# Transformer layer with two gated FFNs, sparse, gated linear and cross attention

A Trainium2 kernel in Tile, and a series of changes to it. Each change is traced through the code, then its result is given.

The kernel runs one layer over 256 rows as two row tiles of 128: a half-step gated FFN, a mixing block of sparse softmax attention and gated linear attention, cross-attention to a memory, and a second half-step FFN. The sync queue loads fp32 weights into the numbered `raw` places; ScalarE and VectorE split them into high and low parts, and TensorE accumulates three products per block in PSUM. `strassen` forms two output column blocks over two of the groups with seven products in place of eight, and `proj` handles single column blocks. Work such as transposes, scores and states is queued with `later` and traced inside a matmul stream by `tick`, which, over four groups, `proj` calls 8 times and `strassen` 15 times. Tile orders all engines by the tracked reads and writes of each tile, and `in_turn` keeps the weight loads, casts and subtractions in code order.

## The inputs

The reference program's inputs, by name, type and shape:

~~~text
x: float32 [1, 256, 2048]
mem: float32 [1, 256, 2048]
ffn1_norm: float32 [1, 2048]
ffn1_w_gate: float32 [1, 2048, 5632]
ffn1_w_up: float32 [1, 2048, 5632]
ffn1_w_down: float32 [1, 5632, 2048]
mix_norm: float32 [1, 2048]
w_in: float32 [1, 2048, 6160]
attn_q_norm: float32 [1, 128]
attn_k_norm: float32 [1, 128]
gla_w_gate2: float32 [1, 16, 512]
gla_b_gate2: float32 [1, 512]
gla_out_norm: float32 [1, 256]
w_out: float32 [1, 2048, 2048]
xattn_norm: float32 [1, 2048]
mem_norm: float32 [1, 2048]
xattn_w_q: float32 [1, 2048, 512]
xattn_w_k: float32 [1, 2048, 512]
xattn_w_v: float32 [1, 2048, 512]
xattn_q_norm: float32 [1, 128]
xattn_k_norm: float32 [1, 128]
xattn_w_o: float32 [1, 512, 2048]
ffn2_norm: float32 [1, 2048]
ffn2_w_gate: float32 [1, 2048, 5632]
ffn2_w_up: float32 [1, 2048, 5632]
ffn2_w_down: float32 [1, 5632, 2048]
~~~

## The kernel

This version passes the check below.

~~~python
from contextlib import ExitStack
import concourse.bass as bass
import concourse.tile as tile
from concourse import mybir
from concourse.masks import make_identity
from concourse._compat import with_exitstack
F32 = mybir.dt.float32
F32R = mybir.dt.float32r
U32 = mybir.dt.uint32
AF = mybir.ActivationFunctionType
ALU = mybir.AluOpType
AX = mybir.AxisListType
PSUM = bass.MemoryType.PSUM
P = 128
S = 256
TT = S // P
D = 2048
NC = D // 512
FF = 5632
NF = FF // 512
EPS = 1e-6
NEG = 1e30
HD = 128
CH = 64
WPRI = 200
WARM = 10
WB = 4
G0 = 2
MEM0 = 1
MEMC = 2
MEMS = 3
PR0 = 2
PR1 = 17
VA = 17
XK = 7
MEML = 3
SCD = 1
SCI = 1
ROPE = 8
XPRI = 170
UB = 20
MRAW = 2
MB = 16
SB = 6
WRAW = 3
FRAW = 3
FWB = 3
PARTS = ((0, 1, 2, 3), (4, 5, 6, 7), (8, 9, 10))
@with_exitstack
def layer_kernel(ctx: ExitStack, tc: tile.TileContext, A: dict, out: bass.AP):
    nc = tc.nc
    V, SC, G, PE, SY = nc.vector, nc.scalar, nc.gpsimd, nc.tensor, nc.sync
    con = ctx.enter_context(tc.tile_pool(name="con", bufs=1))
    wp = ctx.enter_context(tc.tile_pool(name="wp", bufs=1))
    sp = ctx.enter_context(tc.tile_pool(name="sp", bufs=SB))
    st = ctx.enter_context(tc.tile_pool(name="st", bufs=16))
    pa = ctx.enter_context(tc.tile_pool(name="pa", bufs=4, space=PSUM))
    pm = ctx.enter_context(tc.tile_pool(name="pm", bufs=4, space=PSUM))
    phase = {}
    places = list(range(WRAW))
    def open_phase(name, half_step):
        phase.update(half_step=half_step, pool=tc.alloc_tile_pool(name=name, bufs=1, reuse_waits="tile"))
        for tag in ("wh", "wl"):
            if half_step:
                FT(tag, FWB, [P, 4, 512], F32R, tag)
            else:
                FT(tag, WB, [P, 2, 512], F32R, tag)
        if half_step:
            phase["side"] = phase["pool"]
            for i in range(WRAW, WRAW + FRAW):
                FT(f"raw{i}", 1, [P, 4, 512], F32, "raw")
                places.append(i)
            FT("h", 8, [P, 4, S], F32, "h")
    def open_side(name):
        phase["side"] = tc.alloc_tile_pool(name=name, bufs=1, reuse_waits="tile")
    def close_side():
        phase["side"].release()
        places[:] = [i for i in places if i < WRAW]
    def raw_tile(place, shape):
        pool = wp if place < WRAW else phase["side"]
        return pool.tile(shape, F32, tag=f"raw{place}", name="raw", bufs=1)
    def close_phase():
        places[:] = [i for i in places if i < WRAW]
        phase["pool"].release()
    def U(shape, dt, name):
        return phase["pool"].tile(shape, dt, tag="u", name=name, bufs=UB)
    def FT(tag, bufs, shape, dt, name):
        return phase["pool"].tile(shape, dt, tag=tag, name=name, bufs=bufs)
    def W2(shape, name, dt=F32):
        return sp.tile(shape, dt, tag="w", name=name)
    def ST(n, name):
        return st.tile([P, n], F32, tag="st", name=name)
    def PM(shape, name):
        return pm.tile(shape, F32, tag="ps", name=name)
    pend = []
    def later(n, fn):
        pend.append([n, fn])
    def tick():
        due = []
        for e in pend:
            e[0] -= 1
            if e[0] <= 0:
                due.append(e)
        for e in due:
            pend.remove(e)
            e[1]()
    issued = {}
    def in_turn(key, ins):
        if key in issued:
            tc.add_manual_dep(ins.ins, issued[key], mybir.DependencyInfo(
                mybir.DependencyClass.NoSync, mybir.DependencyReason.DATA), reason="weights in turn")
        issued[key] = ins.ins.name
    gain = con.tile([P, 82], F32, name="gain")
    xload, wload = [], []
    open_phase("half1", True)
    with tc.high_priority(100000):
        SY.dma_start(gain, A["gains"])
        for i, (W, g) in enumerate((("gate", 0), ("up", 0), ("gate", 1))):
            raw = raw_tile(i, [P, 4, 512])
            wload.append(raw)
            step = 2 if i else 1
            if i != 1:
                xr = FT("h", 8, [P, 4, S], F32, "xr")
                xload.append(xr)
            for k in range(0, 4, step):
                if i != 1:
                    SY.dma_start(xr[:, k:k + step], A["xT"][g, :, k:k + step])
                SY.dma_start(raw[:, k:k + step], A[f"ffn1_w_{W}"][0, g, :, k:k + step])
    xs = [con.tile([P, TT, 512], F32, name=f"x{c}") for c in range(NC)]
    def load(W, c, g):
        place = places.pop(0)
        if wload:
            return wload.pop(0), place
        with tc.high_priority(WPRI):
            raw = raw_tile(place, list(W.shape[-3:]))
            in_turn("load", SY.dma_start(raw, W[c, g]))
        return raw, place
    def split(wh, wl, src):
        return SC.copy(wh, src), V.tensor_sub(wl, src, wh.bitcast(F32))
    def wsplit(wh, wl, src):
        for key, ins in zip(("cast", "sub"), split(wh, wl, src)):
            in_turn(key, ins)
    def wgroup(W, c, g, fine=None, step=None):
        raw, place = load(W, c, g)
        places.append(place)
        n = W.shape[-1]
        kn = W.shape[-2]
        whole = phase["half_step"]
        m = kn if whole else kn // 2
        for h in range(1 if whole else 2):
            with tc.high_priority(WPRI):
                wh, wl = (FT(x, FWB if whole else WB, [P, m, n], F32R, x) for x in ("wh", "wl"))
                for i in range(0, m, step or m):
                    d = slice(i, i + (step or m))
                    if fine:
                        fine(m * h + i)
                    wsplit(wh[:, d], wl[:, d], raw[:, m * h + d.start:m * h + d.stop])
            ks = [(kn * g + m * h + kk, wh[:, kk], wl[:, kk]) for kk in range(m)]
            for i in range(0, m, kn // 2):
                yield ks[i:i + kn // 2]
    def mm3(acc, lhs, half, first, last, ts=range(TT), seeded=False):
        for t in ts:
            for i, (k, wh, wl) in enumerate(half):
                lh, ll = lhs(k, t)
                PE.matmul(acc[t], lh, wh, start=first and i == 0, stop=False, skip_group_check=seeded)
                PE.matmul(acc[t], lh, wl, start=False, stop=False, skip_group_check=seeded)
                PE.matmul(acc[t], ll, wh, start=False, stop=last and i == len(half) - 1, skip_group_check=seeded)
    def whole(acc, lhs, group, last):
        for i, j in ((0, 0), (1, 0), (0, 1)):
            for t in range(TT):
                for n, w in enumerate(group):
                    PE.matmul(acc[t], lhs(w[0], t)[i], w[1 + j], start=False,
                              stop=last and j == 1 and n == len(group) - 1, skip_group_check=True)
            if i or j:
                tick()
    def new_sums():
        return tuple(phase["side"].tile([P, 2, 4, S], F32R, tag=n, name=n, bufs=1) for n in ("sh", "sl"))
    def sums_of(ga, gb):
        t0, t1 = slice(0, P), slice(P, S)
        sums = new_sums()
        if phase["half_step"]:
            fa, fb = (FT("h", 8, [P, 4, S], F32, n) for n in ("fa", "fb"))
        else:
            fa, fb = (raw_tile(i, [P, 4, S]) for i in (WRAW, WRAW + 1))
        for f, (h, l) in ((fa, ga), (fb, gb)):
            V.tensor_add(f, h.bitcast(F32), l.bitcast(F32))
        V.tensor_sub(fb[:, :, t1], fa[:, :, t1], fb[:, :, t1])
        V.tensor_sub(fa[:, :, t1], fa[:, :, t0], fa[:, :, t1])
        V.tensor_sub(fa[:, :, t0], fb[:, :, t1], fa[:, :, t0])
        V.tensor_add(fb[:, :, t0], fb[:, :, t0], fa[:, :, t0])
        for i, f in enumerate((fa, fb)):
            split(*(x[:, i] for x in sums), f)
        return sums
    def product(acc, lhs, w, start):
        first = start
        for i, j in ((0, 0), (1, 0), (0, 1)):
            for k in range(4):
                PE.matmul(acc, lhs(k)[i], w[k][j], start=first, stop=j == 1 and k == 3, skip_group_check=not start)
                first = False
        tick()
    def strassen(Wl, cl, Wr, cr, lhs, ab, sums, groups, mid=None, last=False):
        a, b = ab
        (ral, pal), (rar, par) = load(Wl, cl, a), load(Wr, cr, a)
        (rbr, pbr), (rbl, pbl) = load(Wr, cr, b), load(Wl, cl, b)
        places.extend((pbl, par, pbr))
        def parts(src):
            large = phase["half_step"]
            m, w = 4 if large else 2, []
            for k in range(0, 4, m):
                with tc.high_priority(WPRI):
                    wh, wl = (FT(x, FWB if large else WB, [P, m, 512], F32R, x) for x in ("wh", "wl"))
                    wsplit(wh, wl, src[:, k:k + m])
                w += [(wh[:, i], wl[:, i]) for i in range(m)]
            return w
        def add(dst, x, y):
            with tc.high_priority(WPRI):
                V.tensor_add(dst, x, y)
        def accumulate(dst, x):
            with tc.high_priority(WPRI):
                G.dma_start(dst, x, accum_op=ALU.add)
        def of(g, t):
            return lambda k: lhs(4 * g + k, t)
        def s_(i):
            g, t = ((1, 1), (0, 0), (0, 1), (1, 0))[i]
            return lambda k: tuple(x[:, g, k, t * P:(t + 1) * P] for x in sums)
        x, y = PM([P, 512], "x"), PM([P, 512], "y")
        c0l, c0r, c1r = (pa.tile([P, 512], F32, tag="acc", name="acc") for _ in range(3))
        product(x, of(a, 0), parts(ral), True)
        with tc.high_priority(WPRI):
            SC.copy(c0l, x)
        add(ral, ral, rar)
        accumulate(rar, rbr)
        product(y, s_(0), parts(ral), True)
        with tc.high_priority(WPRI):
            ys = W2([P, 512], "ys")
            SC.copy(ys, y)
        add(ral, ral, rbr)
        product(x, s_(1), parts(ral), False)
        with tc.high_priority(WPRI):
            V.tensor_sub(c0r, ys, x)
        product(c0l, of(b, 0), parts(rbl), False)
        accumulate(ral, rbl)
        product(x, s_(2), parts(rar), False)
        with tc.high_priority(WPRI):
            V.tensor_sub(c1r, ys, x)
        product(c0r, s_(3), parts(rbr), False)
        if mid:
            mid()
        accs = ((c0l, x), (c0r, c1r))
        for i, g in enumerate(groups):
            end = i == len(groups) - 1
            for j, (acc, W, c) in enumerate(zip(accs, (Wl, Wr), (cl, cr))):
                if last and end and j:
                    both = [w for half in wgroup(W, c, g) for w in half]
                    for t in range(TT):
                        mm3(acc, lhs, both, False, True, (t,), seeded=True)
                    break
                both = [w for half in wgroup(W, c, g) for w in half]
                whole(acc, lhs, both, end)
                if i == j == 0:
                    places.append(pal)
                    product(x, of(b, 1), parts(ral), False)
        return accs
    def proj(W, c, lhs, groups):
        n = W.shape[-1]
        acc = [pa.tile([P, n], F32, tag="acc", name="acc") for _ in range(TT)]
        groups = list(groups)
        for i, g in enumerate(groups):
            for h, half in enumerate(wgroup(W, c, g)):
                mm3(acc, lhs, half, i == 0 and h == 0, i == len(groups) - 1 and h == 1)
                tick()
        return acc
    def plain_pair(Wl, cl, Wr, cr, lhs, groups, fine=None):
        accs = tuple(tuple(pa.tile([P, 512], F32, tag="acc", name="acc") for _ in range(TT)) for _ in range(2))
        for i, g in enumerate(groups):
            for acc, W, c in zip(accs, (Wl, Wr), (cl, cr)):
                own = fine if i == 0 and acc is accs[0] else None
                for h, half in enumerate(wgroup(W, c, g, own, 1 if own else 2)):
                    mm3(acc, lhs, half, i == 0 and h == 0, i == len(groups) - 1 and h == 1)
                    tick()
                if fine and acc is accs[0] and g < NC - 1:
                    fine(4 * g + 4)
        return accs
    def split_from_psum(hi, lo, ps):
        SC.copy(hi, ps)
        V.tensor_sub(lo, ps, hi.bitcast(F32))
    xT = {}
    def xtiles(c):
        hi = con.tile([P, 4, S], F32R, name=f"xTh{c}", tag=f"xTh{c}")
        lo = con.tile([P, 4, S], F32R, name=f"xTl{c}", tag=f"xTl{c}")
        xT[c] = (hi, lo)
        return hi, lo
    def packed_load(src, k0, n):
        xr = U([P, n, S], F32, "xr")
        SY.dma_start(xr, src[k0 // 4, :, k0 % 4:k0 % 4 + n])
        return xr
    def packed(xr, k0, n, hi, lo, g0):
        if n == 1:
            SC.activation(xr[:, 0], xr[:, 0], AF.Copy, scale=gain[:, g0 + k0:g0 + k0 + 1])
        else:
            G.tensor_tensor(xr, xr, gain[:, g0 + k0:g0 + k0 + n].unsqueeze(2).broadcast_to([P, n, S]), op=ALU.mult)
        SC.copy(hi, xr)
        V.tensor_sub(lo, xr, hi.bitcast(F32))
    def sumsq(c, src, ss):
        for t in range(TT):
            junk = W2([P, 512], "junk")
            SC.activation(junk, src[:, t], AF.Square, accum_out=ss[:, t, c:c + 1])
    def norm_chunk(c, src, g0, ss):
        sumsq(c, src, ss)
        def turn():
            hi, lo = xtiles(c)
            for t in range(TT):
                tp = PM([P, 4, P], "tp")
                for j in range(4):
                    PE.transpose(tp[:, j], src[:, t, j * P:(j + 1) * P], ident)
                xg = W2([P, 4, P], "xg")
                V.tensor_tensor(xg, tp, gain[:, g0 + 4 * c:g0 + 4 * c + 4].unsqueeze(2).broadcast_to([P, 4, P]),
                                op=ALU.mult)
                sl = slice(t * P, (t + 1) * P)
                SC.copy(hi[:, :, sl], xg)
                V.tensor_sub(lo[:, :, sl], xg, hi[:, :, sl].bitcast(F32))
        later(1 + 2 * (c % 2), turn)
    def lhs_x(k, t):
        hi, lo = xT[k // 4]
        sl = slice(t * P, (t + 1) * P)
        return hi[:, k % 4, sl], lo[:, k % 4, sl]
    def rpow(dst, src):
        G.tensor_tensor(dst, src, mhalf[:, :src.shape[1]], op=ALU.pow)
    def rstd_of(ss, name):
        tot = ST(TT, name + "t")
        V.tensor_reduce(tot, ss, axis=AX.X, op=ALU.add)
        ms = ST(TT, name + "m")
        V.tensor_scalar(ms, tot, 1.0 / D, EPS, op0=ALU.mult, op1=ALU.add)
        r = con.tile([P, TT], F32, name=name)
        rpow(r, ms)
        return r
    def new_ss(name):
        return con.tile([P, TT, NC], F32, name=name)
    def ffn(pre, r, after, fine=None, last=False):
        wg, wu, wd = (A[f"{pre}_w_{n}"] for n in ("gate", "up", "down"))
        hT = {}
        def turn(f, hs):
            hi, lo = (FT("h", 8, [P, 4, S], F32R, n) for n in ("hTh", "hTl"))
            for t in range(TT):
                tp = PM([P, 4, P], "tp")
                for j in range(4):
                    PE.transpose(tp[:, j], hs[t][:, j * P:(j + 1) * P], ident)
                sl = slice(t * P, (t + 1) * P)
                with tc.high_priority(WPRI):
                    split_from_psum(hi[:, :, sl], lo[:, :, sl], tp)
            hT[f] = (hi, lo)
        def lhs_h(k, t):
            sl = slice(t * P, (t + 1) * P)
            return tuple(p[:, k % 4, sl] for p in hT[k // 4])
        sums = kept = None
        for part in PARTS:
            end = part is PARTS[-1]
            hsums = []
            def sums_h():
                with tc.high_priority(WPRI):
                    hsums.append(sums_of(hT[part[0]], hT[part[1]]))
            def sums_back():
                with tc.high_priority(WPRI):
                    hsums.append(new_sums())
                    for x, d in zip(hsums[-1], kept):
                        G.dma_start(x.bitcast(F32), d)
            for f in part:
                plain = sums is None
                if plain:
                    gate, upv = plain_pair(wg, f, wu, f, lhs_x, range(NC), fine)
                    with tc.high_priority(120):
                        sums = sums_of(xT[2], xT[3])
                    if callable(r):
                        r = r()
                else:
                    gate, upv = strassen(wg, f, wu, f, lhs_x, (2, 3), sums, (0, 1),
                                         mid=sums_h if f == part[-1] else None)
                sg, hs = [], []
                with tc.high_priority(WPRI):
                    for t in range(TT):
                        s = W2([P, 512], "sg")
                        SC.activation(s, gate[t], AF.Silu, scale=r[:, t:t + 1])
                        sg.append(s)
                    for t in range(TT):
                        h = W2([P, 512], "h")
                        V.scalar_tensor_tensor(h, upv[t], r[:, t:t + 1], sg[t], op0=ALU.mult, op1=ALU.mult)
                        hs.append(h)
                later(2, lambda f=f, hs=hs: turn(f, hs))
                if plain:
                    kept = [tc.dram_tile([P, 2, 4, S], F32, name=f"{pre}_{n}") for n in ("sh", "sl")]
                    for x, d in zip(sums, kept):
                        G.dma_start(d, x.bitcast(F32))
            for c in range(0, NC, 2):
                accs = strassen(wd, c, wd, c + 1, lhs_h, part[:2], hsums[0], part[2:],
                                mid=sums_back if c and not end else None, last=last and end and c == NC - 2)
                for d, acc in zip((c, c + 1), accs):
                    for t in range(TT):
                        V.scalar_tensor_tensor(xs[d][:, t], acc[t], 0.5, xs[d][:, t], op0=ALU.mult, op1=ALU.add)
                    if end:
                        after(d)
            sums = hsums[-1]
    def head_scale(acc, r, r2, t, scale_in, sign, name):
        sq = W2([P, 4, HD], "sq")
        SC.activation(sq, acc.rearrange("p (h d) -> p h d", d=HD), AF.Square)
        ss = ST(4, name + "s")
        V.tensor_reduce(ss, sq, axis=AX.X, op=ALU.add)
        ms = ST(4, name + "m")
        a, b = (1.0, HD * EPS) if scale_in else (1.0 / HD, EPS)
        V.tensor_scalar(ms, ss, r2[:, t:t + 1], None, op0=ALU.mult)
        V.tensor_scalar(ms, ms, a, b, op0=ALU.mult, op1=ALU.add)
        rs = ST(4, name + "r")
        rpow(rs, ms)
        f = ST(4, name + "f")
        V.tensor_scalar(f, rs, r[:, t:t + 1], sign, op0=ALU.mult, op1=ALU.mult)
        return f
    def squared(r, name):
        r2 = con.tile([P, TT], F32, name=name)
        V.tensor_mul(r2, r, r)
        return r2
    mhalf = con.tile([P, P], F32, name="mhalf")
    V.memset(mhalf, -0.5)
    warm = ST(1, "warm")
    SC.activation(warm, mhalf[:, 0:1], AF.Silu)
    wps = PM([P, P], "wps")
    for i in range(WARM):
        PE.matmul(wps, mhalf, mhalf, start=True, stop=True)
    ident = con.tile([P, P], F32, name="ident")
    make_identity(nc, ident)
    def first(k):
        if k < 4:
            if k == 0:
                xtiles(0)
            hi, lo = xT[0]
            packed(xload[0][:, k:k + 1], k, 1, hi[:, k:k + 1], lo[:, k:k + 1], 0)
            if k == 3:
                xload.pop(0)
        else:
            with tc.high_priority(WPRI):
                hi, lo = xtiles(k // 4)
                if xload:
                    xr = xload.pop(0)
                else:
                    xr = FT("h", 8, [P, 4, S], F32, "xr")
                    SY.dma_start(xr, A["xT"][k // 4])
                if k > 4:
                    for c in (k // 2 - 4, k // 2 - 3):
                        SY.dma_start(xs[c], A["x"][0, :, c * 512:(c + 1) * 512].rearrange("(t p) d -> p t d", p=P))
                for j in (0, 2):
                    packed(xr[:, j:j + 2], k + j, 2, hi[:, j:j + 2], lo[:, j:j + 2], 0)
    def load_x():
        ss1 = new_ss("ss1")
        for c in range(NC):
            with tc.high_priority(XPRI - 34 * c):
                sumsq(c, xs[c], ss1)
        return rstd_of(ss1, "r1")
    ss2 = new_ss("ss2")
    ffn("ffn1", load_x, lambda c: norm_chunk(c, xs[c], 16, ss2), fine=first)
    r2 = rstd_of(ss2, "r2")
    close_phase()
    open_phase("middle", False)
    win = A["w_in"]
    r2sq = squared(r2, "r2sq")
    rq = con.tile([P, TT], F32, name="rq")
    V.tensor_scalar(rq, r2, float(HD) ** -0.5, None, op0=ALU.mult)
    graw = U([P, 16, 16], F32, "graw")
    SY.dma_start(graw, A["w_rank"])
    ghl = U([P, 16, 32], F32R, "ghl")
    SC.copy(ghl[:, :, 0:16], graw)
    V.tensor_sub(ghl[:, :, 16:32], graw, ghl[:, :, 0:16].bitcast(F32))
    wg2 = U([33, 512], F32, "wg2")
    SY.dma_start(wg2, A["w_rank2"])
    glrT = U([33, S], F32, "glrT")
    G.memset(glrT[32:33, :], 1.0)
    keep = U([P, P], F32, "keep")
    G.memset(keep, 1.0)
    G.memset(keep.rearrange("p (c j) -> p c j", j=CH)[:, :, 0:1], 0.0)
    hm = con.tile([P, 2], F32, name="hm")
    G.memset(hm, 0.0)
    G.memset(hm[0:CH, 0:1], 1.0)
    G.memset(hm[CH:P, 1:2], 1.0)
    cm = U([P, P], U32, "cm")
    SY.dma_start(cm, A["c_chunk"])
    gon = U([P, 256], F32, "gon")
    SY.dma_start(gon, A["gla_out_norm"][0].partition_broadcast(P))
    cnt = U([P, 384], F32, "cnt")
    SY.dma_start(cnt, A["c_count"])
    off = U([P, 384], F32, "off")
    SY.dma_start(off, A["c_mask"])
    open_side("pairs")
    xsums = sums_of(xT[0], xT[1])
    places.extend(range(WRAW, WRAW + MRAW))
    def pair(c):
        return strassen(win, c, win, c + 1, lhs_x, (0, 1), xsums, (2, 3))
    def per_t(name):
        return [U([P, 4, P], F32, name) for _ in range(TT)]
    eb, enb, edec = per_t("eb"), per_t("enb"), per_t("edec")
    qeT, keT, kdT = per_t("qeT"), per_t("keT"), per_t("kdT")
    def gated(which, c):
        acc = proj(win, c, lhs_x, range(4))
        sc_ = []
        for t in range(TT):
            qs = U([P, 512], F32, "qs")
            SC.activation(qs, acc[t], AF.Copy, scale=(rq if which == "q" else r2)[:, t:t + 1])
            sc_.append(qs)
        def turn():
            for t in range(TT):
                tp = PM([P, 4, P], "tp")
                for j in range(4):
                    PE.transpose(tp[:, j], sc_[t][:, j * P:(j + 1) * P], ident)
                if which == "q":
                    V.tensor_mul(qeT[t], tp, eb[t])
                else:
                    V.tensor_mul(keT[t], tp, enb[t])
                    V.tensor_mul(kdT[t], tp, edec[t])
        return turn
    q_turn = gated("q", 6)
    r2b = con.tile([P, TT, 32], F32, name="r2b")
    V.tensor_copy(r2b, r2.unsqueeze(2).broadcast_to([P, TT, 32]))
    gps = PM([32, S], "gps")
    for k in range(16):
        hi, lo = xT[k // 4]
        PE.matmul(gps, ghl[:, k], hi[:, k % 4], start=(k == 0), stop=False)
        PE.matmul(gps, ghl[:, k], lo[:, k % 4], start=False, stop=(k == 15))
    rps = PM([32, S], "rps")
    for t in range(TT):
        PE.matmul(rps[:, t * P:(t + 1) * P], r2b[:, t], ident, start=True, stop=True)
    rrow = W2([32, S], "rrow")
    SC.copy(rrow, rps)
    V.tensor_mul(glrT[0:32, :], gps, rrow)
    def decays():
        zps, lzs = [], []
        for t in range(TT):
            zp = PM([P, 4, P], "zp")
            for h in range(4):
                PE.matmul(zp[:, h], wg2[:, h * P:(h + 1) * P], glrT[:, t * P:(t + 1) * P], start=True, stop=True)
            zps.append(zp)
        for t in range(TT):
            lz = U([P, 4, P], F32, "lz")
            SC.activation(lz, zps[t], AF.Abs)
            lzs.append(lz)
        for t in range(TT):
            SC.activation(lzs[t], lzs[t], AF.Exp, scale=-1.0)
        for t in range(TT):
            SC.activation(lzs[t], lzs[t], AF.Ln, bias=1.0)
        for t in range(TT):
            la = U([P, 4, P], F32, "la")
            V.scalar_tensor_tensor(la, zps[t], 0.0, lzs[t], op0=ALU.min, op1=ALU.subtract)
            cb = U([P, 4, P], F32, "cb")
            for h in range(4):
                V.tensor_tensor_scan(cb[:, h], keep, la[:, h], 0.0, op0=ALU.mult, op1=ALU.add)
            cb4 = cb.rearrange("p h (c j) -> p (h c) j", j=CH)
            bd = U([P, 8, CH], F32, "bd")
            V.tensor_tensor(bd, cb4[:, :, CH - 1:CH].broadcast_to([P, 8, CH]), cb4, op=ALU.subtract)
            SC.activation(eb[t], cb, AF.Exp, scale=1.0 / 16.0)
            SC.activation(enb[t], cb, AF.Exp, scale=-1.0 / 16.0)
            SC.activation(edec[t].rearrange("p h (c j) -> p (h c) j", j=CH), bd, AF.Exp, scale=1.0 / 16.0)
    later(1, decays)
    later(7, q_turn)
    k_turn = gated("k", 7)
    kd = []
    def kd_turn():
        for t in range(TT):
            tp = PM([P, 4, P], "tp")
            for j in range(4):
                PE.transpose(tp[:, j], kdT[t][:, j], ident)
            for c in range(2 if t == 0 else 1):
                k_ = U([P, 4, P], F32, "kd")
                SC.activation(k_, tp, AF.Copy, scale=hm[:, c:c + 1])
                kd.append(k_)
    at = per_t("at")
    for t in range(TT):
        G.memset(at[t], 0.0)
    def gated_scores():
        for t in range(TT):
            ap = PM([P, 4, P], "ap")
            for h in range(4):
                PE.matmul(ap[:, h], keT[t][:, h], qeT[t][:, h], start=True, stop=True)
            V.copy_predicated(at[t], cm.unsqueeze(1).broadcast_to([P, 4, P]), ap)
    later(1, k_turn)
    later(3, gated_scores)
    later(4, kd_turn)
    vg = [[U([P, 512], F32, "vg") for _ in range(TT)] for _ in range(2)]
    og = [[FT("og", 4, [P, 512], F32, "og") for _ in range(TT)] for _ in range(2)]
    sts = {}
    orr = {}
    def states(p2):
        for c in range(3):
            t, j = c // 2, c % 2
            dsp = PM([P, 2, 256], "dsp")
            for hh in range(2):
                PE.matmul(dsp[:, hh], kd[c][:, 2 * p2 + hh], vg[p2][t][:, hh * 256:hh * 256 + 256], start=True, stop=True)
            sh = U([P, 2, 256], F32, "sh")
            if c == 0:
                SC.copy(sh, dsp)
            else:
                for hh in range(2):
                    V.scalar_tensor_tensor(sh[:, hh], sts[p2, c - 1][:, hh],
                                           eb[t][:, 2 * p2 + hh, j * CH + CH - 1:j * CH + CH], dsp[:, hh],
                                           op0=ALU.mult, op1=ALU.add)
            sts[p2, c] = sh
    def outputs(p2):
        oss = ST(4, "oss")
        for t in range(TT):
            op = PM([P, 2, 256], "op")
            for hh in range(2):
                h = 2 * p2 + hh
                PE.matmul(op[:, hh], at[t][:, h], vg[p2][t][:, hh * 256:hh * 256 + 256], start=True, stop=True)
                for c in (2 * t, 2 * t + 1):
                    if c:
                        rows = slice((c % 2) * CH, (c % 2) * CH + CH)
                        PE.matmul(op[rows, hh], qeT[t][:, h, rows], sts[p2, c - 1][:, hh], start=False,
                                  stop=False, skip_group_check=True)
            SC.copy(og[p2][t], op.rearrange("p a b -> p (a b)"))
            for hh in range(2):
                junk = W2([P, 256], "junk")
                SC.activation(junk, og[p2][t][:, hh * 256:hh * 256 + 256], AF.Square,
                              accum_out=oss[:, 2 * t + hh:2 * t + hh + 1])
        om = ST(4, "om")
        V.tensor_scalar(om, oss, 1.0 / 256, EPS, op0=ALU.mult, op1=ALU.add)
        rr = con.tile([P, 4], F32, name=f"orr{p2}")
        rpow(rr, om)
        orr[p2] = rr
    for p2 in range(2):
        acc = proj(win, 8 + p2, lhs_x, range(4))
        for t in range(TT):
            SC.activation(vg[p2][t], acc[t], AF.Copy, scale=r2[:, t:t + 1])
        later(1, lambda p2=p2: states(p2))
        later(3, lambda p2=p2: outputs(p2))
    mT = {}
    def gate_turn(p2, o2s):
        for t in range(TT):
            hi = U([P, 4, P], F32R, "mTh")
            lo = U([P, 4, P], F32R, "mTl")
            tp = PM([P, 4, P], "tp")
            for j in range(4):
                PE.transpose(tp[:, j], o2s[t][:, j * P:(j + 1) * P], ident)
            split_from_psum(hi, lo, tp)
            mT[2 + p2, t] = (hi, lo)
    gb = W2([P, 4, HD], "gb")
    SY.dma_start(gb.rearrange("p a d -> p (a d)"), A["rope_gains"].partition_broadcast(P))
    tab = per_t("tab")
    for t in range(TT):
        SY.dma_start(tab[t], A["c_rope"][t * P:(t + 1) * P])
        G.tensor_tensor(tab[t], tab[t], gb, op=ALU.mult)
    T = {}
    pn = {}
    def roped(which, g, i, c):
        acc = proj(win, c, lhs_x, range(4))
        qns = []
        for t in range(TT):
            f = head_scale(acc[t], r2, r2sq, t, which == "q", 1.0, which)
            un = W2([P, 4, 2, 64], "un")
            for h in range(4):
                SC.activation(un[:, h].rearrange("p s d -> p (s d)"), acc[t][:, h * HD:(h + 1) * HD], AF.Copy,
                              scale=f[:, h:h + 1])
            a_ = tab[t][:, 2 * i].unsqueeze(1).broadcast_to([P, 4, HD])
            t1 = W2([P, 4, HD], "t1")
            G.tensor_tensor(t1, un.rearrange("p h s d -> p h (s d)"), a_, op=ALU.mult)
            t2 = W2([P, 4, 2, 64], "t2")
            for s in range(2):
                b_ = tab[t][:, 2 * i + 1, 64 * s:64 * s + 64].unsqueeze(1).broadcast_to([P, 4, 64])
                V.tensor_tensor(t2[:, :, s], un[:, :, 1 - s], b_, op=ALU.mult)
            qn = U([P, 4, HD], F32, "qn")
            V.tensor_add(qn, t1, t2.rearrange("p h s d -> p h (s d)"))
            qns.append(qn)
        def turn():
            for h0 in (0, 2):
                tp = PM([P, 2, TT, P], "tp")
                for j in range(2):
                    for t in range(TT):
                        PE.transpose(tp[:, j, t], qns[t][:, h0 + j], ident)
                dst = U([P, 2, S], F32, which + "T")
                SC.copy(dst, tp.rearrange("p a t d -> p a (t d)"))
                T[which, g, h0] = dst
        later(ROPE, turn)
    def scores(g, h0):
        qT, kT = T["q", g, h0], T["k", g, h0]
        for j in range(2):
            h = h0 + j
            sc = PM([P, 384], "sc")
            PE.matmul(sc[:, 0:128], qT[:, j, 0:128], kT[:, j, 0:128], start=True, stop=True)
            PE.matmul(sc[:, 128:384], qT[:, j, 128:256], kT[:, j, :], start=True, stop=True)
            s_ = W2([P, 384], "s_")
            mn = ST(2, "mn")
            den = ST(2, "den")
            p_ = W2([P, 384], "p_")
            pc = U([P, 384], F32, "pc")
            for t, sl in ((0, slice(0, 128)), (1, slice(128, 384))):
                V.tensor_tensor_reduce(s_[:, sl], sc[:, sl], off[:, sl], 1.0, 3e38, ALU.add, ALU.min, mn[:, t:t + 1])
                SC.activation(p_[:, sl], s_[:, sl], AF.Exp, bias=mn[:, t:t + 1], scale=-1.0)
                V.scalar_tensor_tensor(pc[:, sl], p_[:, sl], 1.0, cnt[:, sl], op0=ALU.mult, op1=ALU.mult,
                                       accum_out=den[:, t:t + 1])
            rd = ST(2, "rd")
            V.reciprocal(rd, den)
            for t, sl in ((0, slice(0, 128)), (1, slice(128, 384))):
                SC.activation(pc[:, sl], pc[:, sl], AF.Copy, scale=rd[:, t:t + 1])
            pn[g, h] = pc
    def probs_turn(g):
        for h in range(4):
            tp = PM([P, 3, P], "tp")
            for j in range(3):
                PE.transpose(tp[:, j], pn[g, h][:, j * P:(j + 1) * P], ident)
            pT = U([P, 3, P], F32, "pT")
            SC.copy(pT, tp)
            pn[g, h] = pT
    def attend(g, va):
        for h0 in (0, 2):
            hi = U([P, 2, S], F32R, "mTh")
            lo = U([P, 2, S], F32R, "mTl")
            op = PM([P, 2, S], "op")
            for j in range(2):
                h = h0 + j
                hs = slice(h * HD, (h + 1) * HD)
                PE.matmul(op[:, j], va[0][:, hs], pn[g, h][:, 0:2].rearrange("p a b -> p (a b)"), start=True, stop=False)
                PE.matmul(op[:, j, 128:256], va[1][:, hs], pn[g, h][:, 2], start=False, stop=True)
            split_from_psum(hi, lo, op)
            mT[g, "h", h0] = (hi, lo)
    def lhs_m(k, t):
        g = k // 4
        if g >= 2:
            return tuple(p[:, k % 4] for p in mT[g, t])
        return tuple(p[:, k % 2, t * P:(t + 1) * P] for p in mT[g, "h", k % 4 // 2 * 2])
    roped("q", 0, 0, 0)
    roped("k", 0, 1, 2)
    later(ROPE + SCD, lambda: scores(0, 0))
    later(ROPE + SCD + SCI, lambda: scores(0, 2))
    roped("q", 1, 0, 1)
    roped("k", 1, 1, 3)
    later(ROPE + SCD, lambda: scores(1, 0))
    later(ROPE + SCD + SCI, lambda: scores(1, 2))
    later(PR0, lambda: probs_turn(0))
    later(PR1, lambda: probs_turn(1))
    for p2, acc in enumerate(pair(10)):
        o2s = []
        for t in range(TT):
            sr = W2([P, 2, 256], "sr")
            SC.activation(sr, acc[t].rearrange("p (a b) -> p a b", b=256), AF.Silu, scale=r2[:, t:t + 1])
            gs_ = W2([P, 2, 256], "gsr")
            G.tensor_tensor(gs_, sr, gon.unsqueeze(1).broadcast_to([P, 2, 256]), op=ALU.mult)
            o2 = U([P, 512], F32, "o2")
            for hh in range(2):
                vs = slice(hh * 256, hh * 256 + 256)
                V.scalar_tensor_tensor(o2[:, vs], og[p2][t][:, vs], orr[p2][:, 2 * t + hh:2 * t + hh + 1], gs_[:, hh],
                                       op0=ALU.mult, op1=ALU.mult)
            o2s.append(o2)
        later(G0 + 2 * p2, lambda p2=p2, o2s=o2s: gate_turn(p2, o2s))
    later(VA, lambda: attend(0, va[0]))
    later(VA + 1, lambda: attend(1, va[1]))
    va = []
    for acc in pair(4):
        va.append([])
        for t in range(TT):
            v_ = FT("va", 4, [P, 512], F32, "va")
            SC.activation(v_, acc[t], AF.Copy, scale=r2[:, t:t + 1])
            va[-1].append(v_)
    close_side()
    open_side("mem")
    ssm = new_ss("ssm")
    mm = {}
    def mem_chunk(c):
        xrs = [packed_load(A["memT"], 4 * c + j, 2) for j in (0, 2)]
        def split():
            for j in (0, 2):
                hi, lo = (phase["side"].tile([P, 2, S], F32R, tag="m", name=n, bufs=MB) for n in ("memh", "meml"))
                packed(xrs[j // 2], 4 * c + j, 2, hi, lo, 48)
                mm[2 * c + j // 2] = (hi, lo)
        later(MEML, split)
    def mem_sq(c):
        for t in range(TT):
            mr = U([P, 512], F32, "mr")
            SY.dma_start(mr, A["mem"][0, t * P:(t + 1) * P, c * 512:(c + 1) * 512])
            junk = W2([P, 512], "junk")
            SC.activation(junk, mr, AF.Square, accum_out=ssm[:, t, c:c + 1])
    def lhs_mem(k, t):
        return tuple(p[:, k % 2, t * P:(t + 1) * P] for p in mm[k // 2])
    def heads_T(acc, r, rsq, which, gcol, n):
        uns = []
        for t in range(TT):
            f = head_scale(acc[t], r, rsq, t, which == "q", -1.0 if which == "q" else 1.0, "x" + which)
            un = U([P, 4, HD], F32, "un")
            for h in range(4):
                SC.activation(un[:, h], acc[t][:, h * HD:(h + 1) * HD], AF.Copy, scale=f[:, h:h + 1])
            uns.append(un)
        def turn():
            for h0 in (0, 2):
                tp = PM([P, 2, TT, P], "tp")
                for j in range(2):
                    for t in range(TT):
                        PE.transpose(tp[:, j, t], uns[t][:, h0 + j], ident)
                dst = U([P, 2, S], F32, which + "T")
                SC.activation(dst, tp.rearrange("p a t d -> p a (t d)"), AF.Copy, scale=gain[:, gcol:gcol + 1])
                T["x" + which, h0] = dst
        later(n, turn)
    ss3 = new_ss("ss3")
    for c in range(NC):
        later(MEM0 + MEMS * c, lambda c=c: mem_chunk(c))
        later(MEM0 + 1 + MEMS * c, lambda c=c: mem_sq(c))
    for c in range(NC):
        if c == MEMC:
            acc = proj(A["xattn_w_k"], 0, lhs_mem, range(4))
            rm = rstd_of(ssm, "rm")
            rmsq = squared(rm, "rmsq")
            heads_T(acc, rm, rmsq, "k", 81, XK)
        acc = proj(A["w_out"], c, lhs_m, (2, 3, 0, 1))
        for t in range(TT):
            V.tensor_add(xs[c][:, t], acc[t], xs[c][:, t])
        norm_chunk(c, xs[c], 32, ss3)
    r3 = rstd_of(ss3, "r3")
    r3sq = squared(r3, "r3sq")
    acc = proj(A["xattn_w_q"], 0, lhs_x, range(4))
    heads_T(acc, r3, r3sq, "q", 80, 3)
    xp = {}
    def xscores(h0):
        for h in (h0, h0 + 1):
            sc = PM([P, TT, S], "sc")
            for t in range(TT):
                PE.matmul(sc[:, t], T["xq", h0][:, h - h0, t * P:(t + 1) * P], T["xk", h0][:, h - h0], start=True, stop=True)
            mn = ST(2, "mn")
            V.tensor_reduce(mn, sc, axis=AX.X, op=ALU.min)
            den = ST(2, "den")
            p_ = U([P, TT, S], F32, "p_")
            for t in range(TT):
                SC.activation(p_[:, t], sc[:, t], AF.Exp, bias=mn[:, t:t + 1], scale=-1.0, accum_out=den[:, t:t + 1])
            rd = ST(2, "rd")
            V.reciprocal(rd, den)
            for t in range(TT):
                V.tensor_scalar(p_[:, t], p_[:, t], rd[:, t:t + 1], None, op0=ALU.mult)
            xp[h] = p_
    def xprobs_turn(h0):
        for h in (h0, h0 + 1):
            tp = PM([P, 2, TT, P], "tp")
            for t in range(TT):
                for j in range(2):
                    PE.transpose(tp[:, j, t], xp[h][:, t, j * P:(j + 1) * P], ident)
            pT = U([P, 2, S], F32, "pT")
            SC.copy(pT, tp.rearrange("p a b c -> p a (b c)"))
            xp[h] = pT
    later(4, lambda: xscores(0))
    later(5, lambda: xscores(2))
    later(6, lambda: xprobs_turn(0))
    later(7, lambda: xprobs_turn(2))
    ox = {}
    def xattend(h0, vm):
        hi = U([P, 2, S], F32R, "oh")
        lo = U([P, 2, S], F32R, "ol")
        op = PM([P, 2, S], "op")
        for a in range(2):
            for j in range(2):
                PE.matmul(op[:, a], vm[:, j, a * HD:(a + 1) * HD], xp[h0 + a][:, j], start=(j == 0), stop=(j == 1))
        split_from_psum(hi, lo, op)
        ox[h0 // 2] = (hi, lo)
    def lhs_o(k, t):
        return tuple(p[:, k % 2, t * P:(t + 1) * P] for p in ox[k // 2])
    for hv in range(2):
        acc = proj(A["xattn_w_v"], hv, lhs_mem, range(2))
        vm = U([P, TT, 256], F32, "vm")
        for t in range(TT):
            SC.activation(vm[:, t], acc[t], AF.Copy, scale=rm[:, t:t + 1])
        later(3 if hv == 0 else 1, lambda hv=hv, vm=vm: xattend(2 * hv, vm))
    ss4 = new_ss("ss4")
    wo = A["xattn_w_o"]
    for c in range(0, NC, 2):
        pair = (c, c + 1)
        acc = {d: [pa.tile([P, 512], F32, tag="acc", name="acc") for _ in range(TT)] for d in pair}
        gens = {d: wgroup(wo, d, 0) for d in pair}
        for h in range(2):
            for d in pair:
                mm3(acc[d], lhs_o, next(gens[d]), h == 0, h == 1)
                tick()
        for d in pair:
            for t in range(TT):
                V.tensor_add(xs[d][:, t], acc[d][t], xs[d][:, t])
            norm_chunk(d, xs[d], 64, ss4)
    r4 = rstd_of(ss4, "r4")
    close_side()
    close_phase()
    def store(c):
        for t in range(TT):
            SC.dma_start(out[0, t * P:(t + 1) * P, c * 512:(c + 1) * 512], xs[c][:, t])
    open_phase("half2", True)
    ffn("ffn2", r4, store, last=True)
    close_phase()
    assert not pend
def _pack(w, n=512):
    import numpy as np
    w = np.asarray(w)
    kn = 2048 // n
    K, N = w.shape
    return np.ascontiguousarray(w.reshape(K // (P * kn), kn, P, N // n, n).transpose(3, 0, 2, 1, 4))
def _columns(x):
    import numpy as np
    return np.ascontiguousarray(np.asarray(x).T.reshape(NC, 4, P, S).transpose(0, 2, 1, 3))
def _layouts(a):
    import numpy as np
    a = {k: np.asarray(v) for k, v in a.items()}
    r = {"x": a["x"], "mem": a["mem"], "xT": _columns(a["x"][0]), "memT": _columns(a["mem"][0])}
    for n in ("ffn1_w_gate", "ffn1_w_up", "ffn1_w_down", "w_out", "xattn_w_q", "xattn_w_k", "xattn_w_o",
              "ffn2_w_gate", "ffn2_w_up", "ffn2_w_down"):
        r[n] = _pack(a[n][0])
    r["xattn_w_v"] = _pack(a["xattn_w_v"][0], 256)
    r["w_in"] = _pack(a["w_in"][0][:, :6144])
    r["w_rank"] = np.ascontiguousarray(a["w_in"][0][:, 6144:].reshape(16, P, 16).transpose(1, 0, 2))
    r["w_rank2"] = np.concatenate([a["gla_w_gate2"][0], a["gla_w_gate2"][0], a["gla_b_gate2"]], axis=0)
    cols = [a[n][0].reshape(16, P).T for n in ("ffn1_norm", "mix_norm", "xattn_norm", "mem_norm", "ffn2_norm")]
    cols += [a[n].T for n in ("xattn_q_norm", "xattn_k_norm")]
    r["gains"] = np.ascontiguousarray(np.concatenate(cols, axis=1))
    r["gla_out_norm"] = a["gla_out_norm"]
    g = []
    for n in ("attn_q_norm", "attn_k_norm"):
        v = a[n][0]
        g += [v, v[64:], v[:64]]
    r["rope_gains"] = np.concatenate(g)
    return r
def _constants():
    import numpy as np
    half = HD // 2
    inv = np.float32(10000.0) ** (-np.arange(half, dtype=np.float32) / np.float32(half))
    ang = np.arange(S, dtype=np.float32)[:, None] * inv.astype(np.float32)[None, :]
    cos, sin = np.cos(ang), np.sin(ang)
    a, b = np.concatenate([cos, cos], 1), np.concatenate([-sin, sin], 1)
    rope = np.stack([-a, -b, a, b], axis=1).astype(np.float32)
    i, j = np.arange(S)[:, None], np.arange(S)[None, :]
    cnt = np.zeros((S, S), np.float32)
    for w, r in ((128, 1), (512, 4), (2048, 16)):
        cnt += (j <= i) & ((i - j) % r == 0) & ((i - j) // r <= w // r)
    cnt = np.concatenate([cnt[:P, :P], cnt[P:]], axis=1)
    mask = np.where(cnt > 0, 0.0, NEG).astype(np.float32)
    k, q = np.arange(P)[:, None], np.arange(P)[None, :]
    chunk = ((k <= q) & (k // CH == q // CH)).astype(np.uint32)
    return {"c_rope": rope, "c_count": cnt, "c_mask": mask, "c_chunk": chunk}
def kernel(**inputs):
    import numpy as _np
    import concourse.bacc as _bacc
    import concourse.tile as _tile
    from concourse import mybir as _mybir
    from concourse.bass_utils import run_bass_kernel_spmd as _run
    nc = _bacc.Bacc("TRN2", target_bir_lowering=False, num_devices=1)
    arrays, args = {}, {}
    for name, a in list(_layouts(inputs).items()) + list(_constants().items()):
        a = _np.ascontiguousarray(a)
        arrays[f"in_{name}_dram"] = a
        args[name] = nc.dram_tensor(f"in_{name}_dram", a.shape, _mybir.dt.from_np(a.dtype), kind="ExternalInput").ap()
    out = nc.dram_tensor("out_0_dram", (1, S, D), F32, kind="ExternalOutput").ap()
    with _tile.TileContext(nc) as tc:
        layer_kernel(tc, args, out)
    r = _run(nc, [arrays], core_ids=[0])
    return r.results[0]["out_0_dram"]
~~~

## The check

Each version is built for the chip and then run in the instruction-level simulator with its race detector on. The run must end, and the outputs must be finite and agree with the reference within bounds. A version can fail by a data race (a PSUM bank conflict among them), a semaphore race, a deadlock, NaN or inf, wrong values, a read of memory that it has not written, or a refusal by the build. The simulator fills memory that was never written with NaN and refuses most reads of bytes that still belong to an earlier tile. Tile gives a tile its slot at its first write; tiles of one tag take their slots in the order in which the code first writes them, while other ready work may be reordered; a deadlock over slots is found when the kernel is built.

## Change 1, to the kernel above

~~~diff
--- before.py
+++ after.py
@@ -30,8 +30,8 @@
 MEMC = 2
 MEMS = 3
 PR0 = 2
-PR1 = 17
-VA = 17
+PR1 = 19
+VA = 16
 XK = 7
 MEML = 3
 SCD = 1
@@ -620,12 +620,6 @@
         rr = con.tile([P, 4], F32, name=f"orr{p2}")
         rpow(rr, om)
         orr[p2] = rr
-    for p2 in range(2):
-        acc = proj(win, 8 + p2, lhs_x, range(4))
-        for t in range(TT):
-            SC.activation(vg[p2][t], acc[t], AF.Copy, scale=r2[:, t:t + 1])
-        later(1, lambda p2=p2: states(p2))
-        later(3, lambda p2=p2: outputs(p2))
     mT = {}
     def gate_turn(p2, o2s):
         for t in range(TT):
@@ -730,6 +724,12 @@
     later(ROPE + SCD + SCI, lambda: scores(1, 2))
     later(PR0, lambda: probs_turn(0))
     later(PR1, lambda: probs_turn(1))
+    for p2 in range(2):
+        acc = proj(win, 8 + p2, lhs_x, range(4))
+        for t in range(TT):
+            SC.activation(vg[p2][t], acc[t], AF.Copy, scale=r2[:, t:t + 1])
+        later(1, lambda p2=p2: states(p2))
+        later(3, lambda p2=p2: outputs(p2))
     for p2, acc in enumerate(pair(10)):
         o2s = []
         for t in range(TT):
~~~

The change moves the loop that projects columns 8 and 9 into `vg` and queues `states` and `outputs` from before the `roped` calls to just ahead of `pair(10)`, and sets `PR1` to 19 and `VA` to 16. Two things are to be checked: whether `og` and `orr` are written before the `pair(10)` loop reads them, and whether the tiles live together under tag `u` fit `UB` slots.

Over four groups `proj` calls `tick` 8 times and `strassen` 15. `outputs(0)` runs on the third tick of the column 9 projection, `outputs(1)` on the third of `pair(10)`. The loop over `pair(10)` starts after all 15, so `og` and `orr` are written first.

Tag `u` now carries `at`, `eb` and `qeT` (2 each), `kd` (3), `gon`, `cnt` and `off` through the `roped` calls: 12. During the column 8 projection come 4 `pT`, then 2 `kT` beside 2 `qT`: 20. The `sc` matmuls of `scores(1, 0)` free one `qT` and one `kT`, and `vg[0]` takes both slots. The first `pc` finds 20 held.

The instruction writing it also first writes `den`, so the second head's `mn`, later in tag `st`, waits and that head's `sc` stays unread. The three `dsp` of `states(0)` wait for `sh`, behind `pc` in `u`. These four fill `ps`, so `scores(1, 2)` gets no `sc` and the last `qT` and `kT` stay. Every other holder awaits work behind the same full tags; no slot returns.

Verdict: it deadlocks.

Result: the version deadlocked.

~~~text
DeadlockException: Deadlock detected!
Tile pc_6418 (needed by I-6421, InstTensorScalarPtr from kernel.py::685) is waiting for a slot of tag 'u' of pool 'middle' (bufs=20); all of that tag's slots are held by at_5301, at_5302, cnt_4849, eb_4870, eb_4871, gon_4847, kT_6387, kd_5422, kd_5424, kd_5431, off_4851, pT_6253, pT_6259, pT_6265, pT_6271, qT_6165, qeT_4876, qeT_4877, vg_5305, vg_5306.
Tile sc_6480 (needed by I-6481, InstMatmult from kernel.py::675) is waiting for a slot of tag 'ps' of pool 'pm' (bufs=4); all of that tag's slots are held by dsp_6447, dsp_6452, dsp_6458, sc_6429.
Tile raw_6911 (needed by I-6912, InstDMACopy from kernel.py::136) is waiting for a slot of tag 'raw1' of pool 'wp' (bufs=1); all of that tag's slots are held by raw_6653.
[cut]
~~~

## Change 2, to the kernel above

~~~diff
--- before.py
+++ after.py
@@ -29,7 +29,7 @@
 MEM0 = 1
 MEMC = 2
 MEMS = 3
-PR0 = 2
+PR0 = 9
 PR1 = 17
 VA = 17
 XK = 7
@@ -200,8 +200,12 @@
         tick()
     def strassen(Wl, cl, Wr, cr, lhs, ab, sums, groups, mid=None, last=False):
         a, b = ab
-        (ral, pal), (rar, par) = load(Wl, cl, a), load(Wr, cr, a)
-        (rbr, pbr), (rbl, pbl) = load(Wr, cr, b), load(Wl, cl, b)
+        if phase["half_step"]:
+            (ral, pal), (rar, par) = load(Wl, cl, a), load(Wr, cr, a)
+            (rbr, pbr), (rbl, pbl) = load(Wr, cr, b), load(Wl, cl, b)
+        else:
+            (rar, par), (rbr, pbr) = load(Wr, cr, a), load(Wr, cr, b)
+            (ral, pal), (rbl, pbl) = load(Wl, cl, a), load(Wl, cl, b)
         places.extend((pbl, par, pbr))
         def parts(src):
             large = phase["half_step"]
@@ -212,9 +216,9 @@
                     wsplit(wh, wl, src[:, k:k + m])
                 w += [(wh[:, i], wl[:, i]) for i in range(m)]
             return w
-        def add(dst, x, y):
+        def combine(fn, dst, x, y):
             with tc.high_priority(WPRI):
-                V.tensor_add(dst, x, y)
+                fn(dst, x, y)
         def accumulate(dst, x):
             with tc.high_priority(WPRI):
                 G.dma_start(dst, x, accum_op=ALU.add)
@@ -223,26 +227,44 @@
         def s_(i):
             g, t = ((1, 1), (0, 0), (0, 1), (1, 0))[i]
             return lambda k: tuple(x[:, g, k, t * P:(t + 1) * P] for x in sums)
+        def out_of(x, name):
+            with tc.high_priority(WPRI):
+                s = W2([P, 512], name)
+                SC.copy(s, x)
+            return s
         x, y = PM([P, 512], "x"), PM([P, 512], "y")
         c0l, c0r, c1r = (pa.tile([P, 512], F32, tag="acc", name="acc") for _ in range(3))
-        product(x, of(a, 0), parts(ral), True)
-        with tc.high_priority(WPRI):
-            SC.copy(c0l, x)
-        add(ral, ral, rar)
-        accumulate(rar, rbr)
-        product(y, s_(0), parts(ral), True)
-        with tc.high_priority(WPRI):
-            ys = W2([P, 512], "ys")
-            SC.copy(ys, y)
-        add(ral, ral, rbr)
-        product(x, s_(1), parts(ral), False)
-        with tc.high_priority(WPRI):
-            V.tensor_sub(c0r, ys, x)
-        product(c0l, of(b, 0), parts(rbl), False)
-        accumulate(ral, rbl)
-        product(x, s_(2), parts(rar), False)
-        with tc.high_priority(WPRI):
-            V.tensor_sub(c1r, ys, x)
+        if phase["half_step"]:
+            product(x, of(a, 0), parts(ral), True)
+            with tc.high_priority(WPRI):
+                SC.copy(c0l, x)
+            combine(V.tensor_add, ral, ral, rar)
+            accumulate(rar, rbr)
+            product(y, s_(0), parts(ral), True)
+            ys = out_of(y, "ys")
+            combine(V.tensor_add, ral, ral, rbr)
+            product(x, s_(1), parts(ral), False)
+            combine(V.tensor_sub, c0r, ys, x)
+            product(c0l, of(b, 0), parts(rbl), False)
+            accumulate(ral, rbl)
+            product(x, s_(2), parts(rar), False)
+            combine(V.tensor_sub, c1r, ys, x)
+        else:
+            accumulate(rar, rbr)
+            product(x, of(a, 0), parts(ral), True)
+            with tc.high_priority(WPRI):
+                SC.copy(c0l, x)
+            product(c0l, of(b, 0), parts(rbl), False)
+            combine(V.tensor_add, ral, ral, rar)
+            product(x, s_(1), parts(ral), False)
+            us = out_of(x, "us")
+            product(x, s_(2), parts(rar), False)
+            vs = out_of(x, "vs")
+            combine(V.tensor_sub, rar, ral, rbr)
+            accumulate(ral, rbl)
+            product(y, s_(0), parts(rar), True)
+            combine(V.tensor_sub, c0r, y, us)
+            combine(V.tensor_sub, c1r, y, vs)
         product(c0r, s_(3), parts(rbr), False)
         if mid:
             mid()
~~~

The change gives `strassen` a separate load order and product order outside the half-step phases, with `us` and `vs` copied out of `x`, and sets `PR0` to 9. Two things are to be checked: whether `ral` and `rar` hold the sums each product needs after every in-place update, and whether `us` and `vs` fit the `SB` slots of tag `w` beside tiles from callbacks run by `tick`.

Call the loaded blocks LA, LB (left) and RA, RB (right). `accumulate(rar, rbr)` makes `rar` RA+RB, and `parts(ral)` reads LA before any update. Adding `rar` gives `ral` = LA+RA+RB for `s_(1)`; `s_(2)` reads RA+RB. `combine(V.tensor_sub, rar, ral, rbr)` then gives LA+RA for `s_(0)`, and `accumulate(ral, rbl)` the sum of all four for `of(b, 1)`. The half-step branch feeds each product the same operand. `us` and `vs` copy `x` at the two points where that branch subtracts it from `ys`, and tracked tile dependencies order each update.

`us` is copied after tick 3, and both copies are read after tick 5. Ticks 4 and 5 of `pair(10)` run nothing: `turn` is due at 8, `probs_turn(0)` at 9, `scores` at 9 and 10. Tick 4 of `pair(4)` runs `gate_turn(1)`, which takes slots of `ps` and `u` only. Two of six `w` slots are needed.

At tick 9, `u` holds `gon`, `cnt`, `off`, 4 old and 2 new `pc`, 2 `qT`, 2 `kT`: 13. Four `pT` make at most 17 of 20.

Verdict: it passes the check.

Result: the version passed the check.

## Change 3, on top of change 2

~~~diff
--- before.py
+++ after.py
@@ -29,9 +29,9 @@
 MEM0 = 1
 MEMC = 2
 MEMS = 3
-PR0 = 9
-PR1 = 17
-VA = 17
+PR0 = 2
+PR1 = 14
+VA = 16
 XK = 7
 MEML = 3
 SCD = 1
~~~

The change retimes three deferred steps, setting `PR0` to 2, `PR1` to 14 and `VA` to 16. Two things are to be checked: whether `va[0]` and `va[1]` are filled before the tick on which each `attend` runs, and whether `probs_turn(1)` runs after `scores(1, 2)` with tag `u` holding enough free slots for its `pT` tiles.

Each `pair` call ticks 15 times: once in each of seven `product` calls and twice in each of four `whole` calls. Both `attend` callbacks are queued after `pair(10)` returns, with counts 16 and 17. `pair(4)` spends 15, and its loop appends both entries of `va` before another tick. They run on the first two ticks of the first `w_out` projection, which takes groups `(2, 3, 0, 1)` and reaches `mT` of group 0 after four ticks.

`scores(1, 0)`, `scores(1, 2)` and `probs_turn(1)` are queued ahead of `pair(10)` with 9, 10 and 14, so every `pn[1, h]` exists four ticks early. `probs_turn(0)`, on tick 2, reads `pc` tiles written during the last `roped`.

At tick 14 tag `u` holds 4 `pT`, 4 `pc` and `gon`, with `cnt` and `off` counted too: 11 of 20. The transposes feeding each `pT` are the last reads of its `pc`, and even four new tiles before any release make 15. Four `o2` follow; each round of `gate_turn` frees one and adds two, ending at 16.

Verdict: it passes the check.

Result: the version passed the check.

## Change 4, on top of change 2

~~~diff
--- before.py
+++ after.py
@@ -752,6 +752,12 @@
     later(ROPE + SCD + SCI, lambda: scores(1, 2))
     later(PR0, lambda: probs_turn(0))
     later(PR1, lambda: probs_turn(1))
+    for p2 in range(2):
+        acc = proj(win, 8 + p2, lhs_x, range(4))
+        for t in range(TT):
+            SC.activation(vg[p2][t], acc[t], AF.Copy, scale=r2[:, t:t + 1])
+        later(1, lambda p2=p2: states(p2))
+        later(3, lambda p2=p2: outputs(p2))
     for p2, acc in enumerate(pair(10)):
         o2s = []
         for t in range(TT):
~~~

The change inserts, ahead of `pair(10)`, a loop that projects columns 8 and 9 into `vg` and queues `states` and `outputs`, while the identical earlier loop stays in place. Two things are to be checked: whether the tiles of tag `u` kept live until the second loop fit `UB` slots, and whether the second writes of `vg`, `og` and `orr` are ordered correctly against all their readers.

`vg`, `at`, `eb`, `qeT` and `kd` are single sets of tiles that both loops use, so their slots stay held from the first loop to the second: 4 + 2 + 2 + 2 + 3 = 13. `gon`, `cnt`, `off` and two `tab` make 18. The first `roped` adds two `qn`, which its `turn` exchanges for two `qT`: 20. The second `roped` then asks for a `qn`.

`qT` leaves through `scores`, which needs the `kT` made from that `qn`. `tab` has readers in the last two `roped` calls. The waiting `t1` and `t2` of both row tiles hold 4 of 6 `w` slots; the third `roped` takes `un` and `t1` and has none for `t2`. Its second accumulator, the fourth call's two and one of the repeated column 8 projection fill the 4 `acc` slots. The second loop cannot finish, so the 13 stay.

The second writes themselves are ordered: `vg` follows its earlier readers, and `outputs(1)` runs on tick 3 of `pair(10)`, before `og` and `orr` are read. The circle is over slots.

Verdict: it deadlocks.

Result: the version deadlocked.

~~~text
DeadlockException: Deadlock detected!
Tile qn_6088 (needed by I-6089, InstTensorTensor from kernel.py::686) is waiting for a slot of tag 'u' of pool 'middle' (bufs=20); all of that tag's slots are held by at_5301, at_5302, cnt_4849, eb_4870, eb_4871, gon_4847, kd_5414, kd_5416, kd_5423, off_4851, qT_6058, qT_6065, qeT_4876, qeT_4877, tab_5681, tab_5682, vg_5305, vg_5306, vg_5307, vg_5308.
Tile t2_6283 (needed by I-6284, InstTensorTensor from kernel.py::684) is waiting for a slot of tag 'w' of pool 'sp' (bufs=6); all of that tag's slots are held by t1_6083, t1_6106, t1_6281, t2_6085, t2_6108, un_6276.
[cut]
~~~

## Change 5, on top of change 2

~~~diff
--- before.py
+++ after.py
@@ -174,14 +174,11 @@
             if i or j:
                 tick()
     def new_sums():
-        return tuple(phase["side"].tile([P, 2, 4, S], F32R, tag=n, name=n, bufs=1) for n in ("sh", "sl"))
+        return tuple(FT(n, 1, [P, 2, 4, S], F32R, n) for n in ("sh", "sl"))
     def sums_of(ga, gb):
         t0, t1 = slice(0, P), slice(P, S)
         sums = new_sums()
-        if phase["half_step"]:
-            fa, fb = (FT("h", 8, [P, 4, S], F32, n) for n in ("fa", "fb"))
-        else:
-            fa, fb = (raw_tile(i, [P, 4, S]) for i in (WRAW, WRAW + 1))
+        fa, fb = (FT("h", 8, [P, 4, S], F32, n) for n in ("fa", "fb"))
         for f, (h, l) in ((fa, ga), (fb, gb)):
             V.tensor_add(f, h.bitcast(F32), l.bitcast(F32))
         V.tensor_sub(fb[:, :, t1], fa[:, :, t1], fb[:, :, t1])
~~~

The change allocates `sh` and `sl` from the phase pool instead of the side pool, and makes `sums_of` take `fa` and `fb` from tag `h` in every phase. Two things are to be checked: whether the `middle` pool, with eight `h` slots plus `sh` and `sl`, fits in SBUF beside the other open pools, and whether `xsums` stays intact until `pair(4)` has read it.

Per partition, `middle` already holds `u` with 20 slots of 2 KiB (40), `wh` and `wl` with 4 slots of 4 KiB each (32), and `og` and `va` with 4 slots of 2 KiB each (16): 88 KiB. The change adds eight `h` slots of `[P, 4, S]`, 4 KiB each (32), and `sh` and `sl` of `[P, 2, 4, S]`, 8 KiB each (16). The pool asks for 136 KiB.

Beside it, `con` keeps four `x` tiles and eight `xTh` and `xTl` tiles of 4 KiB (48), `wp` three `raw` tiles of 8 KiB (24) and `sp` six of 2 KiB (12): 84 KiB before the small tiles. The SBUF page of the Trainium skill leaves about 208 KiB usable, so less than 124 KiB is free, although `close_phase()` has returned `half1`.

`xsums` would stay intact: the middle phase calls `sums_of` once, so no second tile of tag `sh` or `sl` arrives before `pair(4)` reads them. The pool opened by `open_phase("middle", False)` still has no room.

Verdict: the build refuses it.

Result: the version was refused by the build.

~~~text
ValueError: Not enough space for pool "middle" with 136 kb per partition, max_allocated=0 in MemoryType.SB. There was 121.21875 kb per partition left
  Pool allocated at kernel.py:62
  line 964, in kernel: layer_kernel(tc, args, out)
~~~

## Change 6, on top of change 2

~~~diff
--- before.py
+++ after.py
@@ -200,12 +200,8 @@
         tick()
     def strassen(Wl, cl, Wr, cr, lhs, ab, sums, groups, mid=None, last=False):
         a, b = ab
-        if phase["half_step"]:
-            (ral, pal), (rar, par) = load(Wl, cl, a), load(Wr, cr, a)
-            (rbr, pbr), (rbl, pbl) = load(Wr, cr, b), load(Wl, cl, b)
-        else:
-            (rar, par), (rbr, pbr) = load(Wr, cr, a), load(Wr, cr, b)
-            (ral, pal), (rbl, pbl) = load(Wl, cl, a), load(Wl, cl, b)
+        (ral, pal), (rar, par) = load(Wl, cl, a), load(Wr, cr, a)
+        (rbr, pbr), (rbl, pbl) = load(Wr, cr, b), load(Wl, cl, b)
         places.extend((pbl, par, pbr))
         def parts(src):
             large = phase["half_step"]
~~~

The change makes `strassen` load `ral`, `rar`, `rbr`, `rbl` in that order in every phase, while the middle phase keeps its own product order. Two things are to be checked: whether the places recycled through `places` free up in an order compatible with the `in_turn` chain of loads, and whether `accumulate(rar, rbr)` and the products that follow still read the intended weights.

During its `pair` calls the middle phase has five places of one slot each. Four loads leave one place in the list, and `places.extend((pbl, par, pbr))` queues three behind it; `pal` follows after the first `whole`. Later loads take the spare place, then `pbl`, `par`, `pbr`. The last readers stand in that order: `accumulate(ral, rbl)`, `parts(rar)` for `s_(0)`, `parts(rbr)` for `s_(3)`. They need only the four loaded blocks, and their casts precede the group casts in the `cast` and `sub` chains. `pal` goes to a load after the pair, behind `parts(ral)` for `of(b, 1)`. No load waits for a release that needs a later load.

Each name still gets the same matrix, column and group; only place and turn differ. `parts(ral)` reads the first load. `accumulate(rar, rbr)` depends on the second and third, and its tracked dependencies wait for their completion, the order that the Trainium skill's DMA page asks of a DMA reading another's output. `parts(rbl)` waits for the fourth. The in-place updates keep their code order, so `ral` and `rar` hold the same sums.

Verdict: it passes the check.

Result: the version passed the check.

## Change 7, on top of change 3

~~~diff
--- before.py
+++ after.py
@@ -30,7 +30,7 @@
 MEMC = 2
 MEMS = 3
 PR0 = 2
-PR1 = 14
+PR1 = 19
 VA = 16
 XK = 7
 MEML = 3
~~~

The change raises `PR1` from 14 to 19, so `probs_turn(1)` runs during `pair(4)` instead of `pair(10)`. Two things are to be checked: whether `probs_turn(1)` replaces every `pn[1, h]` before `attend(1, va[1])` reads it, and whether the longer-lived `pc` tiles fit the `UB` slots of tag `u` together with the `o2`, `mTh` and `mTl` tiles.

`probs_turn(1)` is queued with 19 ahead of `pair(10)`, which spends 15 ticks, so it runs on tick 4 of `pair(4)`. `scores(1, 2)` wrote the last `pn[1, h]` on tick 10 of `pair(10)`. `attend(1, va[1])` is queued with 17 after `pair(10)`, two ticks beyond the 15 of `pair(4)`. Before that, `probs_turn(1)` sets `pn[g, h] = pT` for all four heads, and nothing else reads them in between.

At the start of `pair(4)` tag `u` holds 4 `pT`, 4 `pc` and 4 `o2`, 12 of 20, with `gon` past its last reader. On tick 2 each round of `gate_turn(0)` transposes one `o2`, its last read, then writes `mTh` and `mTl`: 14. On tick 4 `probs_turn(1)` precedes `gate_turn(1)` in `pend`. Three transposes end each `pc` before `SC.copy(pT, tp)` writes, so 14 stays; four `pT` before any release would make 18. `gate_turn(1)` ends at 16.

In `ps`, `x` holds one of four slots and `y` is written after this tick, so three serve `tp`.

Verdict: it passes the check.

Result: the version passed the check.
